# A change to a kernel

A Trainium2 kernel in Tile. Each change is traced through the code before it is run; then its result is given, and at the end why.

## The inputs

From the reference program:

~~~python
D_MODEL = 1024
BATCH = 1
SEQ = 512
DEPTH = 2
MIX_A = D_MODEL // 2
RET_HEADS = 4
RET_HEAD_DIM = (D_MODEL - MIX_A) // RET_HEADS
RET_WIDTH = RET_HEADS * RET_HEAD_DIM
IN_COLS = 2 * MIX_A + 4 * RET_WIDTH
CONV_WIDTH = 31
RET_CHUNK = 128
ROPE_BASE = 10000.0
S5_GROUP = 16
S5_GROUPS = D_MODEL // S5_GROUP
S5_STATE = 64
D_FF = 4 * D_MODEL
N_EVEN = (DEPTH + 1) // 2
N_ODD = DEPTH // 2
EPS = 1e-6
kernel_name = "hybrid_conv_retention_s5_adaln_encoder"
_drawn_inputs = setup_inputs
def setup_inputs(seed: int = 0) -> dict:
    key = jax.random.key(seed)
    ks = jax.random.split(key, 32)
    f32 = jnp.float32
    def nrm(k, shape, scale):
        return jax.random.normal(k, shape, f32) * scale
    P, G, Cg = S5_STATE, S5_GROUPS, S5_GROUP
    return {
        "x": nrm(ks[0], (BATCH, SEQ, D_MODEL), 1.0),
        "c": nrm(ks[1], (BATCH, D_MODEL), 1.0),
        "norm_g": 1.0 + nrm(ks[2], (DEPTH, 2, D_MODEL), 0.05),
        "ada_w": nrm(ks[3], (DEPTH, D_MODEL, 6 * D_MODEL), 0.5 * D_MODEL ** -0.5),
        "ada_b": nrm(ks[4], (DEPTH, 6 * D_MODEL), 0.02),
        "w_in": nrm(ks[5], (N_EVEN, D_MODEL, IN_COLS), D_MODEL ** -0.5),
        "conv_w": nrm(ks[6], (N_EVEN, CONV_WIDTH, MIX_A), CONV_WIDTH ** -0.5),
        "conv_b": nrm(ks[7], (N_EVEN, MIX_A), 0.02),
        "cln_g": 1.0 + nrm(ks[8], (N_EVEN, MIX_A), 0.05),
        "cln_b": nrm(ks[9], (N_EVEN, MIX_A), 0.02),
        "w_out": nrm(ks[10], (N_EVEN, MIX_A + RET_WIDTH, D_MODEL), (MIX_A + RET_WIDTH) ** -0.5),
        "s5_lam_re": -0.5 + nrm(ks[11], (N_ODD, 2, G, P), 0.01),
        "s5_lam_im": math.pi * jnp.arange(P, dtype=f32) + nrm(ks[12], (N_ODD, 2, G, P), 0.01),
        "s5_log_step": jax.random.uniform(ks[13], (N_ODD, 2, G), f32,
                                          math.log(1e-3), math.log(1e-1)),
        "s5_b_re": nrm(ks[14], (N_ODD, 2, G, P, Cg), (2 * Cg) ** -0.5),
        "s5_b_im": nrm(ks[15], (N_ODD, 2, G, P, Cg), (2 * Cg) ** -0.5),
        "s5_c_re": nrm(ks[16], (N_ODD, 2, G, Cg, P), 0.5),
        "s5_c_im": nrm(ks[17], (N_ODD, 2, G, Cg, P), 0.5),
        "s5_d": nrm(ks[18], (N_ODD, D_MODEL), 1.0),
        "w_glu_a": nrm(ks[19], (N_ODD, D_MODEL, D_MODEL), D_MODEL ** -0.5),
        "w_glu_b": nrm(ks[20], (N_ODD, D_MODEL, D_MODEL), D_MODEL ** -0.5),
        "w_fc1": nrm(ks[21], (DEPTH, D_MODEL, D_FF), D_MODEL ** -0.5),
        "w_fc2": nrm(ks[22], (DEPTH, D_FF, D_MODEL), D_FF ** -0.5),
        "norm_f": 1.0 + nrm(ks[23], (D_MODEL,), 0.05),
    }
def setup_inputs(seed=0):
    import zlib
    import numpy as np
    out = dict(_drawn_inputs(seed))
    spreads = {}
    factors = {'conv_b': 8.0,
     'cln_g': 7.474,
     'cln_b': 27.933,
     's5_lam_re': 200.0,
     's5_lam_im': 27.128,
     's5_log_step': 37.392,
     's5_b_re': 37.008,
     's5_b_im': 36.624,
     's5_c_re': 35.352,
     's5_c_im': 36.2}
    for name, (base, spread) in spreads.items():
        noise = np.random.default_rng([zlib.crc32(name.encode()), seed]).standard_normal(out[name].shape)
        drawn = base * np.exp(spread * noise) if base else spread * noise
        out[name] = jnp.asarray(drawn.astype(out[name].dtype))
    for name, factor in factors.items():
        out[name] = (out[name] * factor).astype(out[name].dtype)
    return out
~~~

## The kernel

This version passes the check below. Parts that the changes do not touch are left out, as marked.

~~~python
import math
import numpy as np
import concourse.bacc as bacc
import concourse.bass as bass
import concourse.tile as tile
from concourse import mybir
from contextlib import ExitStack
from concourse.bass_utils import run_bass_kernel_spmd as _run
F32 = mybir.dt.float32
F32R = mybir.dt.float32r
I32 = mybir.dt.int32
AF = mybir.ActivationFunctionType
ALU = mybir.AluOpType
MUL, ADD, SUB = ALU.mult, ALU.add, ALU.subtract
P = 128
S = 512
D = 1024
NT = D // P
# ... lines 19 to 22 left out
L = 8
NK = S // L
# ... lines 25 to 121 left out
class Kern:
    def __init__(self, tc, a):
# ... lines 124 to 128 left out
        self.pin = False
# ... lines 130 to 145 left out
    def work(self, shape=(P, 512), dt=F32):
        return self.wk.tile(list(shape), dt, name="wk", tag="wk")
    def mm(self, out, lhsT, rhs, start=True, stop=True, **kw):
        i = self.nc.tensor.matmul(out, lhsT=lhsT, rhs=rhs, start=start, stop=stop, **kw)
        if self.pin:
# ... lines 151 to 158 left out
    def keep(self, i):
        if self.pin:
# ... lines 161 to 178 left out
    def gemm(self, src, count, xs, done, group=1, pace=0.0, onto=(), last=True):
# ... lines 180 to 182 left out
        while m < count:
            g = min(gs[min(gi, len(gs) - 1)], count - m)
            gi += 1
            ws = [next(src) for _ in range(g)]
            add = bool(onto)
            pss = [onto.pop(0) if add else self.psum() for _ in range(g)]
            for k in range(8):
                for w, ps in zip(ws, pss):
                    self.mm3(ps, w, k, xs[k], k == 0 and not add, k == 7 and (last or m < count // 2))
            for j, ps in enumerate(pss):
# ... lines 193 to 225 left out
    def add_sq(self, i, t, last=False):
# ... lines 227 to 231 left out
        else:
            sq = self.work()
# ... lines 234 to 238 left out
    def stats(self, early=lambda: None):
        self.nc.scalar.activation(self.work()[:, 0:1], self.ssq[:, 0:1], AF.Sqrt)
# ... lines 241 to 263 left out
    def norm_tiles(self, tiles, pb, gs, sh):
        nc, pin = self.nc, self.tc.keep_in_program_order
        hs = []
        def end():
            t, i, hi, lo = hs[-1]
            pin(nc.vector.scalar_tensor_tensor(lo, t, sh[:, i:i + 1], hi.bitcast(F32), ADD, SUB))
            hs[-1] = hi, lo
        for n, i in enumerate(tiles):
            t = self.work()
            pin(nc.vector.scalar_tensor_tensor(t, self.x[i], gs[:, i:i + 1], pb, MUL, MUL))
# ... lines 274 to 313 left out
    def ada_out(self, l, n, v):
# ... lines 315 to 317 left out
        if self.pin:
# ... lines 319 to 342 left out
    def silu_c(self, tiles):
        nc = self.nc
        for k, t in enumerate(tiles):
            self.load(t, self.a["c_row"][:, k * 512:(k + 1) * 512].broadcast_to([P, 512]))
            sg = self.work()
# ... lines 348 to 350 left out
    def ada_dve(self, l, ns, raws=()):
        nc = self.nc
        for n in ns:
            raws = list(raws) or [self.raw.tile([P, 1024], F32, name="raw", tag="raw") for _ in range(2)]
# ... lines 355 to 368 left out
    def ada_half(self, l, n):
        ts = [self.hp.tile([P, 512], F32, name="hh", tag="hh") for _ in range(4)]
# ... lines 371 to 377 left out
    def mixer0(self):
        nc, tc, a = self.nc, self.tc, self.a
        with ExitStack() as st:
# ... lines 381 to 387 left out
            with tc.tile_pool(name="first", bufs=1) as first:
                def ld(n):
                    sc = [first.tile([P, 1024], F32, name="ra", tag="ra", bufs=4) for _ in range(2)]
# ... lines 391 to 394 left out
                self.pin = True
                pss = [self.psum() for _ in self.cb]
                for k, ps in enumerate(pss):
# ... lines 398 to 400 left out
                for t, ps in zip(self.cb, pss):
# ... lines 402 to 432 left out
                self.pin = False
            pss = [ps for _, ps in us]
# ... lines 435 to 450 left out
            def av_done(m, ps):
                i = m // 2
                if m % 2 == 0:
                    sg = self.work()
# ... lines 455 to 465 left out
            for m, ps in enumerate(pss):
# ... lines 467 to 472 left out
            def rope_done(which):
                def f(m, ps):
                    t1 = self.work()
                    t2 = self.work()
                    sw = self.work()
# ... lines 478 to 488 left out
            vps = [self.psum() for _ in range(4)]
            for u in range(4):
                hi, lo, _ = next(src)
# ... lines 492 to 507 left out
            def g_done(m, ps):
                sg = self.work()
# ... lines 510 to 532 left out
            def values(h):
# ... lines 534 to 536 left out
                sq = self.work()
# ... lines 538 to 540 left out
            def gate_unit(m):
                self.gemm(src, 1, hs, lambda _, ps: g_done(m, ps), pace=2.0)
# ... lines 543 to 555 left out
            def ln_norm(r):
                pb = self.psum()
                self.bcast(pb, r)
                for i in range(4):
                    nc.vector.scalar_tensor_tensor(acc[i], acc[i], cvp[:, 4 + i:5 + i], pb, MUL, MUL)
                    sg = self.work()
# ... lines 562 to 579 left out
            ws = [next(src) for _ in range(4)]
            pss = [self.psum() for _ in ws]
            def out_units(ks, xs):
                for k in ks:
                    for w, ps in zip(ws, pss):
# ... lines 585 to 599 left out
            for _ in self.bg2:
# ... lines 601 to 603 left out
            def o_done(m, ps):
# ... lines 605 to 611 left out
                if m == 0:
                    cb = dp.enter_context(tc.tile_pool(name="cb", bufs=1, reuse_waits="tile"))
# ... lines 614 to 616 left out
                if m == 4:
                    for _ in dve:
                        pass
                    self.ada_fill(0, 22)
            for m, ps in enumerate(pss):
                o_done(m, ps)
            del ws
            self.gemm(src, 4, as_ + rs, lambda m, ps: o_done(m + 4, ps))
            dp.close()
    def open_fp(self):
        self.stack.enter_context(self.tc.tile_pool(name="fpad", bufs=1, side="right", reuse_waits="tile")).tile(
            [P, 8], F32, name="fpad")
        self.fp = self.stack.enter_context(
            self.tc.tile_pool(name="fp", bufs=8, side="right", reuse_waits="tile"))
# ... lines 631 to 640 left out
    def mlp(self, l, pace=0.0, each=lambda n: None):
# ... lines 642 to 649 left out
        rb, hs, cm, pss = self.mlp_begin(l, src, shift)
        src.loads, src.splits = 3, 2
        self.silu_c([self.xp.tile([P, S], F32, name="x", tag="x") for _ in range(2)])
        bg = self.by_group()
        held = []
        for q in range(4):
            fs = []
            def f_done(m, ps, c=None):
                r = self.work()
# ... lines 659 to 663 left out
                f = self.work()
# ... lines 665 to 671 left out
            if q == 0:
                for m, ps in enumerate(pss):
# ... lines 674 to 678 left out
            def o_done(n, ps):
# ... lines 680 to 691 left out
                if q == 3:
                    if n in (0, 4):
                        next(bg)
                    if n >= 6:
                        self.glu.ahead(3, n - 4)
# ... lines 697 to 700 left out
    def mlp_begin(self, l, src, shift):
        nc = self.nc
        ws = [next(src) for _ in range(2)]
        pss = [self.psum() for _ in ws]
        def ahead(*ks):
            def f():
                for k in ks:
                    for w, ps in zip(ws, pss):
# ... lines 709 to 711 left out
        def shifts():
            vm.extend(self.vecmat(shift, [lambda k, w=w: w[2][:, k * P:(k + 1) * P] for w in ws]))
        pb = self.rstd(ahead(0, 1), ahead(2, 3), ahead(4, 5), shifts, ahead(6, 7))
        cps, row = vm
        rb = self.work()
# ... lines 717 to 722 left out
        return rb, hs, cm, pss
    def mlp_last(self, out):
# ... lines 725 to 794 left out
        for q, np_ in enumerate(rounds):
            u, its_ = 2 * firsts[q], items(np_)
            splits += [(split_fc1(m), at[True, m]) for m in range(u + (q > 0), u + 2 * np_)]
            for n in range(0, len(its_), 2):
# ... lines 799 to 801 left out
                splits.append((split_items(q, its), max(at[False, u + 2 * i + s] for _, i in its for s in range(2))))
# ... lines 803 to 806 left out
        rb, hs, cm, pss = self.mlp_begin(1, src, shift)
# ... lines 808 to 812 left out
        wr = st2.enter_context(tc.tile_pool(name="wr", bufs=6, reuse_waits="tile"))
# ... lines 814 to 822 left out
        gt = [self.xp.tile([P, S], F32, name="x", tag="x") for _ in range(2)]
        for h in range(2):
            nc.gpsimd.dma_start(gt[h], self.d_g[4 * h:4 * h + 4].rearrange("(o m) p -> o (m p)", o=1).broadcast_to([P, S]))
        def hidden(u, ps):
            r = self.work()
# ... lines 828 to 832 left out
            f = self.work()
# ... lines 834 to 841 left out
        def lefts(i, fa, fb):
            s12, s34 = self.work(), self.work()
# ... lines 844 to 856 left out
        cs = {}
        chain = {}
        def put(b, c):
            for t in range(2):
                ps = chain[c][t]
                if (b, t) not in cs:
                    cs[b, t] = self.xp.tile([P, S], F32, name="x", tag="x")
                    A.copy(cs[b, t], ps)
                else:
                    V.tensor_tensor(cs[b, t], ps, cs[b, t], ADD)
# ... lines 867 to 869 left out
        for u in range(2):
            fr[u] = hidden(u, pss[u])
# ... lines 872 to 902 left out
        with tc.tile_pool(name="fpad", bufs=1, side="right", reuse_waits="tile") as fpad, \
                tc.tile_pool(name="fq", bufs=8, side="right", reuse_waits="tile") as fq, \
                tc.tile_pool(name="fin", bufs=1, reuse_waits="tile") as fin:
# ... lines 906 to 909 left out
            def add_sums():
                t, h = adds.pop(0)
                m, g = self.work(), slice(h * 512, h * 512 + 512)
                V.tensor_tensor(m, cs[(t // 2, h), t % 2], gt[h], MUL)
# ... lines 914 to 933 left out
            E = 29 - PL
# ... lines 935 to 941 left out
            ws = [next(src) for _ in range(32 - PL - E)]
            A.activation(self.work()[:, 0:1], self.one, AF.Sqrt)
            for t in range(4):
                s = self.sm.tile([P, 2], F32, name="ss", tag="ss", bufs=4)
                for h in range(2):
                    for n, w in enumerate(ws):
# ... lines 948 to 950 left out
                    A.activation(self.work(), x, AF.Square, accum_out=s[:, h:h + 1])
                r = self.rsqrt(s, 1, 1.0 / D, True)
                for h in range(2):
                    g = slice(h * 512, h * 512 + 512)
                    o = self.work()
# ... lines 956 to 969 left out
        def tt(o, x, y, op=MUL):
            V.tensor_tensor(o, x, y, op)
            charge(o)
# ... lines 973 to 989 left out
    def s5_powers(self, w1, w2, fr, fi, wo):
        nc, tc, a = self.nc, self.tc, self.a
        V = nc.vector
        tt, ts, stt, cp, cmul, take = self.ops()
# ... lines 994 to 999 left out
        with tc.tile_pool(name="pa", bufs=1, reuse_waits="tile") as pa:
            t1, t2, t3, t4, t5 = (small() for _ in range(5))
# ... lines 1002 to 1042 left out
            def parts(v, bits):
                res = []
                for _ in range(3):
# ... lines 1046 to 1122 left out
            for _ in range(3):
# ... lines 1124 to 1148 left out
            fpr, fpi = (wide().rearrange("p (m g) -> p m g", m=8) for _ in range(2))
# ... lines 1150 to 1176 left out
            B = 8
# ... lines 1178 to 1191 left out
    def s5_matrices(self, pl):
        nc, tc, a = self.nc, self.tc, self.a
        tt, ts, stt, cp, cmul, take = self.ops()
# ... lines 1195 to 1204 left out
        B = 8
        with tc.tile_pool(name="pb", bufs=1, reuse_waits="tile") as pb_:
# ... lines 1207 to 1245 left out
            for b in range(G // B):
# ... lines 1247 to 1267 left out
                for s in range(2):
# ... lines 1269 to 1275 left out
                    cr, ci, cs = [bct(t, dict(i=1)) for t in (bc[:, 0], bc[:, 1], csum)]
                    wr, wd, ws = [bct(t, dict(c=1)) for t in (wo[0][:, gsl], wdif, wsum)]
                    g2 = lambda t: t.rearrange("p (g q) -> p g q", g=4)
                    tt(v4(w1), cs, wr)
                    tt(v4(w2), ci, ws)
# ... lines 1281 to 1323 left out
    def by_group(self):
        nc = self.nc
        chan, w = self.work(), self.work()
        self.gsh = self.work()[:, 0:2 * G]
# ... lines 1328 to 1337 left out
    def s5(self):
        nc, tc, a = self.nc, self.tc, self.a
        B = 8
        N = B * 66
        tiles = dict(bufs=1, reuse_waits="tile")
        def pin(i):
            return tc.keep_in_program_order(i)
        def tt(*args):
            pin(nc.vector.tensor_tensor(*args))
        with tc.tile_pool(name="s5", **tiles) as sp:
            mats = {}
            def load(b, *names):
# ... lines 1350 to 1352 left out
                for n in names:
                    shape, src = {"wi": ([P, B, 2, P], self.d_wi[:, gsl]), "cs": ([P, 3, B * NK], self.d_tab[b]),
                                  "tt": ([P, B, P], self.d_t[:, gsl]), "e": ([P, B, 2, P], self.d_e[:, gsl])}[n]
                    t = sp.tile(shape, F32, name=n, tag=n, bufs=2)
                    self.load(t[:, 0:2] if n == "cs" else t, src)
                    mats[n, b] = t
            load(0, "wi", "cs")
            srcs = self.glu.srcs
            U = 4
            ws = self.glu.units
            self.glu.ahead(4, 3)
            load(0, "tt", "e")
            load(1, "wi")
            gsh = self.gsh
            sr = sp.tile([P, 2, B, 66], F32, name="sr")
            nc.vector.memset(sr[:, :, :, 0:66:65], 0.0)
            dcys = []
            for n in range(2):
                d = sp.tile([P, B, 66], F32, name=f"dcy{n}")
                nc.vector.memset(d[:, :, 0:1], 0.0)
                dcys.append(d)
            def decays(b):
                d = dcys[b % 2]
                m = self.m8[:, b * B:(b + 1) * B].rearrange("p (g o) -> p g o", o=1)
                pin(nc.scalar.copy(d[:, :, 1:66], m.broadcast_to([P, B, 65])))
                cs = mats["cs", b]
                pin(nc.scalar.mul(cs[:, 2], cs[:, 1], -1.0))
            def turn(out, src):
                n = src.shape[0]
                i = nc.tensor.transpose(out, src, self.ident[0:n, 0:n])
                if self.pin:
                    pin(i)
            us, mid_u = [], {}
            def turn_u(i):
                ps = self.psum()
                for j in range(4):
                    turn(ps[:, j * P:(j + 1) * P], self.x[i][:, j * P:(j + 1) * P])
                mid_u[i] = ps
            def mid(i):
                ps = mid_u.pop(i)
                t = sp.tile([64, B, 4, 2, 16], F32, name="tu", tag="tu")
                for q in range(2):
                    for j in range(4):
                        o = t[:, :, j, q]
                        v = ps[64 * q:64 * q + 64, j * P:(j + 1) * P].rearrange("p (g c) -> p g c", g=B)
                        w = r[64 * q:64 * q + 64, j:j + 1]
                        pin(nc.scalar.activation(o, v, AF.Identity, scale=w))
                mid_u[i] = t.rearrange("p g j q c -> p g (j q c)")
            def turn_u2(i):
                t = mid_u.pop(i)
                ps = self.psum()
                for g in range(B):
                    turn(ps[:, g * NK:(g + 1) * NK], t[:, g])
                u = self.hp.tile([P, B, NK], F32, name="hl", tag="hl")
                for g in range(B):
                    v, n = ps[:, g * NK:(g + 1) * NK], i * B + g
                    pin(nc.scalar.activation(u[:, g], v, AF.Identity, scale=gsh[:, n:n + 1],
                                             bias=gsh[:, G + n:G + n + 1]))
                us.append([u[:, g] for g in range(B)])
            def first_u():
                px = mid_u.pop(0)
                us.append([])
                hs = []
                for h in range(2):
                    t = self.work()[0:64].rearrange("p (g j q c) -> p g j q c", g=4, j=4, q=2)
                    for q in range(2):
                        v = px[64 * q:64 * q + 64].rearrange("p (j h g c) -> p h j g c", j=4, h=2, g=4)[:, h]
                        w = r[64 * q:64 * q + 64, 0:4].rearrange("p (j g c) -> p j g c", g=1, c=1)
                        tt(t[:, :, :, q].rearrange("p g j c -> p j g c"), v, w.broadcast_to([64, 4, 4, 16]), MUL)
                    hs.append(t.rearrange("p g j q c -> p g (j q c)"))
                u = self.hp.tile([P, B, NK], F32, name="hl", tag="hl")
                for h, t in enumerate(hs):
                    ps = self.psum()
                    for g in range(4):
                        turn(ps[:, g * NK:(g + 1) * NK], t[:, g])
                    o = u[:, 4 * h:4 * h + 4]
                    w = gsh.rearrange("p (n g o) -> p n g o", n=2, o=1)[:, :, 4 * h:4 * h + 4]
                    tt(o, ps[:, 0:256].rearrange("p (g k) -> p g k", g=4), w[:, 0].broadcast_to([P, 4, NK]), MUL)
                    tt(o, o, w[:, 1].broadcast_to([P, 4, NK]), ADD)
                    us[0] += [o[:, g] for g in range(4)]
            p3 = lambda q: q.rearrange("p (g k) -> p g k", g=B)
            def inputs(b):
                wi = mats.pop(("wi", b))
                sps = [self.psum(), self.psum()]
                for r in range(2):
                    for g in range(B):
                        for h, u in ((slice(0, 64), us[b][g]), (slice(64, P), us[b][g][:, ::-1])):
                            self.mm(sps[r][h, g * NK:(g + 1) * NK], wi[:, g, r, h], u,
                                    tile_position=(0, h.start))
# ... lines 1442 to 1451 stand in the diff
                    pin(nc.vector.tensor_tensor_scan(flat(xt[:, r]), flat(dcys[b % 2]), flat(sr[:, r]), 0.0, MUL, ADD))
                xs = xt[:, :, :, 0:64]
                w = sp.tile([P, 4, B, NK], F32, name="w", tag="w", bufs=1)
                tt(w[:, 0:2], xs, cs[:, 0::2], MUL)
# ... lines 1456 to 1462 stand in the diff
                t, e = mats.pop(("tt", b)), mats.pop(("e", b))
                yp = self.psum()
                for n in range(4):
                    for x, w in ((us[b], t), (hx[0], e[:, :, 0]), (hx[1], e[:, :, 1])):
                        for half in range(2):
                            g = 4 * half + n
                            self.mm(yp[64 * half:64 * half + 64, n * P:(n + 1) * P], x[g], w[:, g, :],
                                    x is us[b], x is hx[1], tile_position=(0, 64 * half))
                zy = sp.tile([64, L, 2, 4, 16], F32, name="zy", tag="zy")
                for q in range(2):
                    pin(nc.scalar.activation(zy[:, :, q].rearrange("p i g c -> p g i c"),
                                             yp[64 * q:64 * q + 64].rearrange("p (g i c) -> p g i c", g=4, i=L),
                                             AF.Gelu_apprx_tanh))
                yt[b] = zy.rearrange("p i q g c -> p i (q g c)")
            def turn_z(b):
                zy = yt.pop(b)
                ps = self.psum()
                for i in range(L):
                    self.mm(ps[:, i * NK:(i + 1) * NK], zy[:, i], self.ident[0:64, 0:64], i == 0, i == L - 1, is_transpose=True)
                hi = self.hp.tile([P, 512], F32R, name="hh", tag="hh")
                pin(nc.scalar.copy(hi, ps))
                zs.append((hi, ps))
            def low(b):
                hi, ps = zs[b]
                self.mm(ps, neg, hi, False, True, skip_group_check=True)
                lo = self.hp.tile([P, 512], F32R, name="hl", tag="hl")
                pin(nc.scalar.copy(lo, ps))
                zs[b] = (hi, lo)
            gate = self.modc(1, 2)
            keep = {}
            def done(n, ps):
                m = n // 2
                if n % 2 == 0:
                    sg = self.work()
                    nc.scalar.activation(sg, ps, AF.Sigmoid)
                    keep[m] = sg
                    return
                t = self.work()
                nc.vector.tensor_tensor(t, ps, keep.pop(m), MUL)
                nc.vector.scalar_tensor_tensor(self.x[m], t, gate[:, m:m + 1], self.x[m], MUL, ADD)
                self.add_sq(m, self.x[m], m == 7)
                if pres is None:
                    self.pre(1, m)
                else:
                    pres.append(m)
            pss, pres = [], []
            def glu(b, ws, pss):
                for w, ps in zip(ws, pss):
                    self.mm3(ps, w, b, zs[b], b == 0, b == 7)
            decays(0)
            blks, self.fill = self.fill, []
            self.pin = True
            turn_u(0)
            turn_u(1)
            r = self.stats()
            ends = []
            def vecs(blks):
                for blk in blks:
                    l, n, ps = self.ada_mm(blk)
                    row = self.sm.tile([P, 64], F32, name="adr", tag="adr", bufs=4)
                    self.keep(nc.scalar.copy(row, ps))
                    ends.append((l, n, row))
            vecs(blks)
            neg = self.acc.tile([P, 512], F32R, name="ssq", tag="ssq")[:, 0:P]
            nc.scalar.mul(neg, self.ident, -1.0)
            raw = self.glu.raws.pop(0)
            hi = self.split_hi(raw)
            first_u()
            ws.append(self.split_unit(raw, hi))
            sps = inputs(0)
            mid(1)
            vecs(self.fill2[:1])
            turn_u2(1)
            load(1, "cs")
            self.pin = True
            load(1, "tt", "e")
            load(2, "wi")
            for b in range(8):
                cur = sps
# ... lines 1542 to 1548 stand in the diff
                    turn_u(b + 2)
                if b == 7:
                    adas = [self.ada_mm(blk) for blk in adas]
                if b + 2 < 8:
                    mid(b + 2)
                hx = scan(b, cur)
                if b + 1 < 8:
                    decays(b + 1)
                    sps = inputs(b + 1)
                if b >= 1:
                    low(b - 1)
                if b >= 1:
                    load(b + 1, "tt", "e")
                load(b + 3, "wi")
                load(b + 2, "cs")
                if b + 2 < 8:
                    turn_u2(b + 2)
                if b == 4:
                    raws = [self.load_unit(srcs.pop(0)) for _ in range(3)]
                if b == 5:
                    adas = [(1, n, self.ada_load(1, n)) for n in (16, 17)]
                if b == 0:
                    for _ in range(2):
                        self.ada_end(*ends.pop(0))
                    vecs(self.fill2[1:])
                    nc.scalar.activation(self.work()[:, 0:1], us[0][0][:, 0:1], AF.Gelu_apprx_tanh)
# ... lines 1575 to 1580 stand in the diff
                        t = sp.tile([P, B, 2, P], F32R, name="w2", tag=tag, bufs=2).rearrange("p g r c -> p (g r c)")
                        w2.append((t[:, 0:1024], t[:, 1024:2048]))
                        pin(nc.scalar.copy(w2[-1][0], r))
                    glu(6, ws, pss)
                outputs(b, hx)
            for r, w in zip(raws, w2):
                tt(w[1], r, w[0].bitcast(F32), SUB)
            for m in adas:
                self.ada_end(*m)
            src = Stream(self, srcs)
            src.ahead(3, 0)
            p2 = [self.psum(), self.psum()]
            for k in range(3):
                glu(k, w2, p2)
            turn_z(7)
            for k in range(3, 5):
                glu(k, w2, p2)
            low(7)
            glu(7, ws, pss)
            self.pin = False
            for n, ps in enumerate(pss):
                done(n, ps)
            src.ahead(3, 3)
            p2.append(self.psum())
            for k in range(5, 8):
                glu(k, w2[:2], p2)
            for n in range(2):
                done(n + U, p2[n])
            for k in range(8):
                glu(k, w2[2:], p2[2:])
            done(U + 2, p2[2])
        self.open_fp()
        for i in pres:
            self.pre(1, i)
        pres = None
        self.bg.append(self.ada_dve(1, [18, 19, 12, 13, 14, 15, 20, 21]))
        if True:
            k = U + len(w2)
            self.gemm(src, 14 - k, zs, lambda n, ps: done(n + k, ps), pace=0.25)
            self.drain()
            self.ada_fill(1, 22)
            self.gemm(src, 2, zs, lambda n, ps: done(n + 14, ps))
    def run(self, out):
        nc, tc, a = self.nc, self.tc, self.a
        PS, DR = bass.MemoryType.PSUM, bass.MemoryType.DRAM
        with tc.tile_pool(name="cst", bufs=1) as cst, \
                tc.tile_pool(name="xp", bufs=10) as self.xp, \
                tc.tile_pool(name="hp", bufs=8) as self.hp, \
                tc.tile_pool(name="raw", bufs=7) as self.raw, \
                tc.tile_pool(name="wh", bufs=4) as self.wh, \
                tc.tile_pool(name="wl", bufs=4) as self.wl, \
                tc.tile_pool(name="wk", bufs=8) as self.wk, \
                tc.tile_pool(name="acc", bufs=1) as self.acc, \
                tc.tile_pool(name="sm", bufs=2) as self.sm, \
                tc.tile_pool(name="dr", bufs=1, space=DR) as dr, \
                tc.tile_pool(name="pp", bufs=8, space=PS) as self.pp:
            def ct(name, shape):
                return cst.tile(shape, F32, name=name)
            cc = ct("cc", [P, NT + 3])
            self.cT = cc[:, 0:NT]
            self.one, self.sel, self.mean = (cc[:, NT + n:NT + n + 1] for n in range(3))
            nc.gpsimd.memset(self.mean, 1.0 / 512)
            nc.gpsimd.memset(self.one, 1.0)
            nc.gpsimd.memset(self.sel, 0.0)
            for g in range(4):
                nc.gpsimd.memset(self.sel[32 * g:32 * g + 1], 1.0)
            cs = self.work()[:, 0:NT]
            nc.sync.dma_start(self.cT, a["cT"])
            self.ident = ct("ident", [P, P])
            nc.sync.dma_start(self.ident, a["k_id"])
            nc.scalar.activation(cs, self.cT, AF.Sigmoid)
            nc.vector.tensor_tensor(self.cT, self.cT, cs, MUL)
            self.x = []
            for i in range(8):
                x = self.xp.tile([P, S], F32, name="x", tag="x")
                nc.sync.dma_start(x, a["x"][i])
                self.x.append(x)
            self.ng = ct("ng", [P, 32])
            self.adab = ct("adab", [P, 96])
            self.mod = ct("mod", [P, 96])
# ... lines 1661 to 1673 left out
            with tc.tile_pool(name="pl", bufs=1, reuse_waits="tile") as pl:
                self.bg.append(self.s5_matrices(pl))
                self.glu = Stream(self, [a[n][m, 0] for m in range(8) for n in ("w_gb", "w_ga")])
                ada = self.ada_either(1, list(range(8)), [3,4,5,6,7])
                self.mlp(0, 3.6, self.charged(ada))
                for _ in ada:
# ... lines 1680 to 1693 left out
def kernel(**inputs):
    arrays = _layout(inputs)
    o = build(lambda tc, a, out: Kern(tc, a).run(out), arrays, (4, P, D))
    o = o.reshape(L, NK, D).transpose(1, 0, 2).reshape(1, S, D)
    return np.ascontiguousarray(o)
~~~

## The check

Each version is built for the chip and then run in the instruction-level simulator with its race detector on. The run must end, and the outputs must be finite and agree with the reference within bounds. A version can fail by a data race, a semaphore race, a deadlock, NaN or inf, wrong values, a read of memory that it has not written, or a refusal by the build. The simulator fills memory that was never written with NaN and refuses most reads of bytes that still belong to an earlier tile. Tile gives a tile its slot at its first write; tiles of one tag take their slots in the order in which the code first writes them, while other ready work may be reordered; a deadlock over slots is found when the kernel is built.

## Change 1, to the kernel above

~~~diff
--- before.py
+++ after.py
@@ -1442,10 +1442,11 @@
                 return sps
             def scan(b, sps):
                 cs = mats.pop(("cs", b)).rearrange("p r (g k) -> p r g k", g=B)
-                w = sp.tile([P, 4, B, NK], F32, name="w", tag="w", bufs=1)
+                w = [self.work() for _ in range(4)]
                 for n, r, s in ((0, 0, 0), (3, 0, 2), (1, 1, 1), (2, 1, 0)):
-                    tt(w[:, n], p3(sps[r]), cs[:, s], MUL)
-                tt(sr[:, :, :, 1:65], w[:, 0::2], w[:, 1::2], ADD)
+                    tt(p3(w[n]), p3(sps[r]), cs[:, s], MUL)
+                for r in range(2):
+                    tt(sr[:, r, :, 1:65], p3(w[2 * r]), p3(w[2 * r + 1]), ADD)
                 xt = sp.tile([P, 2, B, 66], F32, name="xt", tag="xt", bufs=1)
                 flat = lambda t: t.rearrange("p g k -> p (g k)")
                 for r in range(2):
@@ -1456,7 +1457,7 @@
                 tt(w[:, 2:4], xs[:, ::-1], cs[:, 0:2], MUL)
                 o = sp.tile([P, 2, B, NK], F32, name="hx", tag="hx", bufs=1)
                 tt(o[0:64], w[0:64, 0::2], w[0:64, 1::2], ADD)
-                tt(o[64:128], w[64:128, 0::2, :, ::-1], w[64:128, 1::2, :, ::-1], ADD)
+                pin(nc.gpsimd.tensor_tensor(o[64:128], w[64:128, 0::2, :, ::-1], w[64:128, 1::2, :, ::-1], ADD))
                 return [[o[:, r, g] for g in range(B)] for r in range(2)]
             zs, yt = [], {}
             def outputs(b, hx):
@@ -1542,7 +1543,7 @@
                 if b >= 2:
                     if not pss:
                         pss = [self.psum() for _ in ws]
-                    glu(b - 2, ws, pss)
+                    glu(b - 2, ws[:2], pss[:2])
                 if b >= 1:
                     turn_z(b - 1)
                 if b + 2 < 8:
@@ -1575,6 +1576,8 @@
                 if b == 1:
                     for m in ends:
                         self.ada_end(*m)
+                if b >= 2:
+                    glu(b - 2, ws[2:], pss[2:])
                 if b == 7:
                     w2 = []
                     for r, tag in zip(raws, ("wi", "wi", "e")):
~~~

### Trace

1. The diff, in order.
 - `scan`: the first `w` (tag "w", bufs=1, pool `sp`, [P,4,8,64]) becomes four `self.work()` tiles (tag "wk", 8 slots, [P,512]). The single add into `sr` becomes two, one per r.
 - `scan`: the add into `o[64:128]` moves from the vector engine to GpSimd, still inside `pin`. It touches "hx" and the second "w".
 - Loop, b>=2: the early `glu` takes only `ws[:2]`, `pss[:2]`.
 - Loop, b>=2: `glu(b - 2, ws[2:], pss[2:])` is added after the b==1 block and before the b==7 block and `outputs`. It touches two PSUM tiles.

2. Shapes of the new products. `p3` splits 512 columns as g=8, k=64, so `p3(w[n])` is [128,8,64]. `p3(sps[r])` and `cs[:, s]` are the same. Each product has one PSUM input and one SBUF input, on Vector, with fp32 output into SBUF. That obeys the Trainium skill's PSUM page, where a Vector instruction may take at most one tensor from PSUM.

3. Is the pairing unchanged? The old add used `w[:, 0::2]` = planes 0,2 and `w[:, 1::2]` = planes 1,3, giving sr[0]=w0+w1 and sr[1]=w2+w3. The new one adds `w[2*r]` and `w[2*r+1]`: r=0 gives 0+1, r=1 gives 2+3. Products: w0=sps0·cs0, w3=sps0·cs2, w1=sps1·cs1, w2=sps1·cs0, as before. Destination `sr[:, r, :, 1:65]` is [128,8,64]. Columns 0 and 65 keep the memset zeros. The values are bitwise the same.

4. Does anything still use the list `w` as a tile? After the scans, `w = sp.tile([P, 4, B, NK], ..., tag="w", bufs=1)` stands in context and rebinds the name. `tt(w[:, 0:2], xs, cs[:, 0::2])` writes planes 0,1 and `tt(w[:, 2:4], ...)` writes planes 2,3 before the adds read them. All four planes have a writer. The local name `r` in `scan` does not touch the outer `r` that `mid` reads.

5. Can the wk slots run out? Slots go out at first write, so in each scan the order is w0, w3, w1, w2, whatever the list order. All four are free once the two adds finish, and these adds depend on the four products and, from b=1, on the previous trip's scans, which read `sr`. `self.gsh` is a wk tile and stays live until the last `turn_u2`, i.e. i=7 at b=5. Trip b=0: gsh plus 4 gives 5 of 8; `first_u`'s two tiles are released by their transposes in front of `inputs(0)`, which `scan(0)` reads anyway. The dummy activation at b==0 takes one more and needs only `us[0]`. Trip b=1: 5 live plus a possibly unfinished dummy makes 6. If `stats` hands back `r` in a wk tile (its lines are left out), the count is 7. Trip b=7: gsh is dead, 4 live. No product waits on a tile released only by something behind it.

6. Would a strict rotation of slots instead make a product wait on gsh? A product of `scan(0)` or `scan(1)` could land on gsh's slot, whose last reader is at b=5 on Scalar, fed by later PE work; that would be a cycle. Slots are taken from a free pool, each tile released after its own accessors. The cycle does not arise.

7. GpSimd operands. `o` is from `sp` and so is `w`: both SBUF, so the no-PSUM rule is kept. Dtype is F32 throughout. The pattern is 64 partitions from 64, free dims 2 (step 1024), 8 (step 64), 64 (step -1): three free dims on each input. The output has the same extents, 2·8·64. Partitions come from dim 0 only. The addition is the same fp32 sum.

8. Is the GpSimd add ordered? It reads `w` planes written by Vector; Tile records that read-after-write and puts in the semaphore. `o[0:64]` is written by Vector, `o[64:128]` by GpSimd, disjoint partitions. The matmuls in `outputs` read both `hx` halves and wait for both engines. Trip b=1: `w` (bufs=1) cannot be rewritten until the GpSimd read of trip 0 has released it; "hx" waits for the matmuls of `outputs(0)`. Both waits point at earlier program positions. The Trainium skill's GPSIMD page warns about a Pool instruction reading what another Q7 core wrote in the preceding one; the source here comes from Vector under a wait, so that warning does not bite. Port sharing between Vector and GpSimd only costs time.

9. Could the pinned GpSimd add block loads on its queue? Which engine `self.load` uses is left out. If it were this one, the tt, e, wi and cs loads after `scan(b)` wait on slots freed by `outputs(b-1)` (tt, e), `inputs(b+1)` (wi) and `scan(b)` (cs), and the `load_unit` and `ada_load` calls at b==4 and b==5 wait on raw slots freed by work in front of the loop. None of those depends on a later GpSimd instruction, so there is no cycle.

10. PSUM tiles and the `glu` split. At b=2 the early half writes pss0, pss1. Then come `turn_z(1)` (1), `turn_u(4)` (1) and cur sps (2): 6 live, where 8 were live before. After the scan come the new sps (2), while cur's 2, the `turn_u` tile, and the `turn_z` tile after `low(1)` go free. `turn_u2` adds 1. At the late half: 2+2+1 plus pss2, pss3 = 7, then `yp` makes 8, and the `turn_u2` tile is freed by pinned Scalar work already issued. From b=3 all four pss are held, as before, and the late half allocates nothing.

11. Accumulation order. For pss[2:] the k sequence is 0 at b=2, ..., 5 at b=7, then `glu(6, ws, pss)` directly after it, and `glu(7, ...)` after the loop. The start with b==0 is still the first write into each of these banks, and the stop is at 7. Nothing reads pss before `done`. Is `zs[b-2]` complete? `low(b-2)` ran in trip b-1: for b=2, `low(0)` at b=1. It is (hi, lo) by then. `pss` exists since the early half creates it in the same trip. `ws` has 4 members (U=4, the last appended before the loop), so 2 and 2.

12. Do longer-lived operands upset the hp slots? zs tiles live until the closing `glu` calls anyway. At b=5 hl holds lo0..lo4 and us5..us7 = 8, as before. The moved matmuls free nothing that another first write needs.

13. Weighing. No fault followed from any step. The riskiest new access is the GpSimd read of `w[64:128]` beside Vector's rewrite of the one-slot "w" and its half of "hx"; it is closed by `tag="w", bufs=1` under Tile's tracked dependencies. Next is the wk pressure with gsh held, closed by 5 to 7 live of 8. The forecast is that the version runs to the end with unchanged values.

Verdict before the run: it passes the check (chance of passing: 87 in 100).

### Result

The version passed the check. It also gave the right result on a Trainium2 chip.

## Why change 1 passed

A near version was refused by the build:

~~~text
ValueError: Not enough space for pool "s5" with 92.375 kb per partition, max_allocated=0 in MemoryType.SB. There was 84.90625 kb per partition left
  Pool allocated at kernel.py:1347
  line 1698, in kernel: o = build(lambda tc, a, out: Kern(tc, a).run(out), arrays, (4, P, D))
  line 1693, in build: body(tc, args, out)
  line 1698, in <lambda>: o = build(lambda tc, a, out: Kern(tc, a).run(out), arrays, (4, P, D))
  line 1628, in run: with tc.tile_pool(name="cst", bufs=1) as cst, \
~~~

From that version to this one:

~~~diff
--- before.py
+++ after.py
@@ -1443,8 +1443,9 @@
             def scan(b, sps):
                 cs = mats.pop(("cs", b)).rearrange("p r (g k) -> p r g k", g=B)
-                w = sp.tile([P, 4, B, NK], F32, name="w", tag="w", bufs=2)
+                w = [self.work() for _ in range(4)]
                 for n, r, s in ((0, 0, 0), (3, 0, 2), (1, 1, 1), (2, 1, 0)):
-                    tt(w[:, n], p3(sps[r]), cs[:, s], MUL)
-                tt(sr[:, :, :, 1:65], w[:, 0::2], w[:, 1::2], ADD)
+                    tt(p3(w[n]), p3(sps[r]), cs[:, s], MUL)
+                for r in range(2):
+                    tt(sr[:, r, :, 1:65], p3(w[2 * r]), p3(w[2 * r + 1]), ADD)
                 xt = sp.tile([P, 2, B, 66], F32, name="xt", tag="xt", bufs=1)
                 flat = lambda t: t.rearrange("p g k -> p (g k)")
@@ -1452,5 +1453,5 @@
                     pin(nc.vector.tensor_tensor_scan(flat(xt[:, r]), flat(dcys[b % 2]), flat(sr[:, r]), 0.0, MUL, ADD))
                 xs = xt[:, :, :, 0:64]
-                w = sp.tile([P, 4, B, NK], F32, name="w", tag="w", bufs=2)
+                w = sp.tile([P, 4, B, NK], F32, name="w", tag="w", bufs=1)
                 tt(w[:, 0:2], xs, cs[:, 0::2], MUL)
                 tt(w[:, 2:4], xs[:, ::-1], cs[:, 0:2], MUL)
~~~

The tightest place is the space of pool "s5". One `[P, 4, B, NK]` F32 tile takes 4 · 8 · 64 · 4 = 8192 bytes, or 8 KiB per partition. The near version gave both `w` tiles `bufs=2`, and the message reports 92.375 kb wanted against 84.90625 left, 7.46875 too much. With one slot the pool comes to 84.375 by the same count, which fits with 0.53125 spare.

The line that keeps this is `w = sp.tile([P, 4, B, NK], F32, name="w", tag="w", bufs=1)`. The first-stage products now sit in `w = [self.work() for _ in range(4)]`, 2 KiB each. They use the eight slots already reserved by `tc.tile_pool(name="wk", bufs=8)`, so nothing grows. The one remaining "w" slot holds only the second-stage products.

Values stay the same: `p3(w[2 * r]), p3(w[2 * r + 1])` pairs planes 0 with 1 and 2 with 3, as `w[:, 0::2], w[:, 1::2]` did. By the code and Tile's tracking, the GpSimd add waits for Vector's products, and the next trip's write waits for that read. Both its operands are in SBUF, as the skill's GPSIMD page requires. The split `glu` calls keep k in order for every PSUM tile.

The trace in hindsight. Steps 5 and 6 decided the wk slots, step 8 the GpSimd ordering, and steps 10 and 11 the PSUM split. No step formed the space of "s5", the limit that the near version broke. The trace therefore gave sound reasons for order and slots but left out the closest margin. Steps 5 and 9 rested partly on left-out lines: where `stats` keeps `r`, and which queue `self.load` uses. Step 6 argued from the free pool. The result settles that the build found no slot cycle, that the GpSimd operands were accepted, and that the values held, on the chip too. It does not show where `r` lives.

To carry over. When scratch tiles move between pools or a tag's `bufs` changes, multiply the tile's bytes per partition by the slots added and compare that with the space left; then check that the receiving pool's live tiles still fit its existing slots.
